# A change to a kernel

A Trainium2 kernel in Tile. Each change is traced through the code before it is run; then its result is given, and at the end why.

## The inputs

From the reference program:

~~~python
D_MODEL = 1024
BATCH = 1
SEQ = 512
DEPTH = 2
HEAD_DIM = 64
A_GROUPS = ((128, 1), (512, 4), (2048, 16))
A_HEADS_PER_GROUP = 4
A_HEADS = A_HEADS_PER_GROUP * len(A_GROUPS)
A_WIDTH = A_HEADS * HEAD_DIM
B_HEADS = D_MODEL // HEAD_DIM
B_WIDTH = B_HEADS * HEAD_DIM
N_A = DEPTH // 2
N_B = DEPTH - N_A
D_FF = 2816
CONV_W = 3
ROPE_DIM = HEAD_DIM // 4
ROPE_THETA = 500000.0
BLK = 128
EPS = 1e-6
NEG = -1e30
kernel_name = "yoco_dilated_fox_convffn_trunk"
_drawn_inputs = setup_inputs
def setup_inputs(seed: int = 0) -> dict:
    key = jax.random.key(seed)
    ks = jax.random.split(key, 14)
    def nrm(k, shape, fan_in):
        return jax.random.normal(k, shape, jnp.float32) * fan_in ** -0.5
    return {
        "x": jax.random.normal(ks[0], (BATCH, SEQ, D_MODEL), jnp.float32),
        "norm_gains": 1.0 + 0.05 * jax.random.normal(ks[1], (DEPTH, 4, D_MODEL), jnp.float32),
        "w_qkv_a": nrm(ks[2], (N_A, D_MODEL, 3 * A_WIDTH), D_MODEL),
        "w_o_a": nrm(ks[3], (N_A, A_WIDTH, D_MODEL), A_WIDTH),
        "w_q_b": nrm(ks[4], (N_B, D_MODEL, B_WIDTH), D_MODEL),
        "w_o_b": nrm(ks[5], (N_B, B_WIDTH, D_MODEL), B_WIDTH),
        "kv_norm": 1.0 + 0.05 * jax.random.normal(ks[6], (D_MODEL,), jnp.float32),
        "w_kvf": nrm(ks[7], (D_MODEL, 2 * B_WIDTH + B_HEADS), D_MODEL),
        "b_f": 3.0 + 0.5 * jax.random.normal(ks[8], (B_HEADS,), jnp.float32),
        "w_up": nrm(ks[9], (DEPTH, D_MODEL, 2 * D_FF), D_MODEL),
        "conv_w": nrm(ks[10], (DEPTH, CONV_W, 2 * D_FF), CONV_W),
        "conv_b": 0.01 * jax.random.normal(ks[11], (DEPTH, 2 * D_FF), jnp.float32),
        "w_down": nrm(ks[12], (DEPTH, D_FF, D_MODEL), D_FF),
    }
def setup_inputs(seed=0):
    import zlib
    import numpy as np
    out = dict(_drawn_inputs(seed))
    spreads = {}
    factors = {'conv_b': 4.734}
    for name, (base, spread) in spreads.items():
        noise = np.random.default_rng([zlib.crc32(name.encode()), seed]).standard_normal(out[name].shape)
        drawn = base * np.exp(spread * noise) if base else spread * noise
        out[name] = __import__('jax').numpy.asarray(drawn.astype(out[name].dtype))
    for name, factor in factors.items():
        out[name] = (out[name] * factor).astype(out[name].dtype)
    return out
~~~

## The kernel

This version passes the check below. Parts that the changes do not touch are left out, as marked.

~~~python
import itertools
from contextlib import ExitStack
import concourse.bass as bass
import concourse.tile as tile
from concourse import mybir
from concourse.masks import make_identity
from concourse._compat import with_exitstack
F32 = mybir.dt.float32
F32R = mybir.dt.float32r
BF16 = mybir.dt.bfloat16
AF = mybir.ActivationFunctionType
ALU = mybir.AluOpType
D = 1024
T = 512
# ... lines 15 to 20 left out
NEG = -1e30
BIG = 3.0e38
SEVEN = tuple(range(3, 22))
ND = NF // 2
# ... lines 25 to 27 left out
class Weights:
    def __init__(self, nc, new_raw, new_pair, pieces):
        self.nc, self.new_raw, self.new_pair, self.pieces = nc, new_raw, new_pair, pieces
        self.ahead, self.ahead_dma = 4, 2
        self.raw, self.ready, self.half_done = {}, {}, []
# ... lines 33 to 51 left out
        raw, pair = self.half_done[-1]
        self.nc.scalar.activation(pair[:, 1], raw, AF.Copy, scale=-1.0)
    def low(self):
        if self.half_done:
            raw, pair = self.half_done.pop()
            for s in HALVES[self.n_split < 2]:
                self.nc.vector.tensor_tensor(pair[:, 1, s], raw[:, s], pair[:, 0, s].bitcast(F32), ALU.subtract)
            if self.n_split in self.kept:
                self.kept[self.n_split] = raw
            self.ready[self.n_split] = (pair[:, 0], pair[:, 1])
            self.n_split += 1
    def take(self, k):
        self.load(self.n_split + k + self.ahead_dma)
        raws = [self.raw.pop(self.n_split + i) for i in range(k)]
        self.n_split += k
        return raws
    def low_added(self):
        if self.half_done:
            raw, pair = self.half_done.pop()
            self.nc.gpsimd.dma_start(pair[:, 1], raw, accum_op=ALU.add)
            self.ready[self.n_split] = (pair[:, 0], pair[:, 1])
            self.n_split += 1
# ... lines 74 to 76 left out
    def split(self, n):
        while self.n_split < min(n, len(self.pieces)):
            if self.n_split in self.added:
                self.high_added()
                continue
            self.high()
            self.low()
    def get(self):
        self.n_get += 1
        self.split(self.n_get + self.ahead - 1)
        return self.ready.pop(self.n_get - 1)
@with_exitstack
def trunk_kernel(ctx, tc, x, norm_gains, w_qkv_a, w_o_a, w_q_b, w_o_b, kv_norm, w_kvf, b_f,
                 w_up, conv_w, conv_b, w_down, rope, out):
    nc = tc.nc
    act, dve, pool, pe, sp = nc.scalar, nc.vector, nc.gpsimd, nc.tensor, nc.sync
    cst = ctx.enter_context(tc.tile_pool(name="cst", bufs=1))
    p8 = ctx.enter_context(tc.tile_pool(name="p8", bufs=16))
    p4 = ctx.enter_context(tc.tile_pool(name="p4", bufs=10))
    p2 = ctx.enter_context(tc.tile_pool(name="p2", bufs=8))
    sml = ctx.enter_context(tc.tile_pool(name="sml", bufs=6))
    psp = ctx.enter_context(tc.tile_pool(name="psp", bufs=8, space=bass.MemoryType.PSUM))
    def t8(shape, dt=F32, name="t8"):
        return p8.tile(shape, dt, tag="t8", name=name)
    def t4(shape, dt=F32, name="t4"):
        return p4.tile(shape, dt, tag="t4", name=name)
    def t2(shape, dt=F32, name="t2"):
        return p2.tile(shape, dt, tag="t2", name=name)
    def bank(shape, name="bank"):
        return psp.tile(shape, F32, tag="ps", name=name)
# ... lines 107 to 113 left out
    def add(f):
        pieces.append(f)
# ... lines 116 to 131 left out
        add(lambda raw, s=s: [(raw.rearrange("p (k c) -> p k c", k=2), cols(wqkv, 2 * s, 2, 1792, 512))])
    def add_rows(w, chunks):
        for kc in chunks:
            add(lambda raw, kc=kc: [(raw, w[kc * 128:(kc + 1) * 128, :])])
    def add_cols(w, c):
        add(lambda raw, c=c: [(raw.rearrange("p (k c) -> p k c", k=8), cols(w, 0, 8, c, 128))])
# ... lines 138 to 141 left out
    dT = [tc.dram_tile([ND, 128, 2048], F32, name=f"dT{l}") for l in range(2)]
    def add_ffn(l):
        starts.append(len(pieces))
# ... lines 145 to 155 left out
        add_rows(w_down[l], range(1, NF, 2))
    add_rows(w_o_a[0], range(6))
# ... lines 158 to 164 left out
        add(lambda raw, s=s: [(by_two(raw), values_cols(2 * s, 0))])
    for c in range(4):
        add_cols(w_kvf, c * 128)
    for s in range(2):
        add(lambda raw, s=s: [(by_two(raw), values_cols(4 + 2 * s, 1))])
    for c in range(4, 7):
        add_cols(w_kvf, c * 128)
    add_cols(w_q_b[0], 0)
# ... lines 173 to 179 stand in the diff
        if n >= 6:
            return t4([128, 1024], name="wraw")
        if n % 2 == 0:
            early.append(t8([128, 2, 1024], name="wearly"))
        return early[-1][:, n % 2]
    W = Weights(nc, new_raw, lambda: t8([128, 2, 1024], F32R, name="w"), pieces)
    W.kept = {v0: None, v0 + 1: None}
    W.added = {n + i for n in starts for i in range(2 * SEVEN[0])}
    ctx.enter_context(tc.manual_schedule())
    h = cst.tile([128, NB, D], F32, name="h")
    H2 = (slice(0, 512), slice(512, 1024))
    def load_x(b, i):
        sp.dma_start(h[:, b, H2[i]], xv[b * 128:(b + 1) * 128, H2[i]])
    def load_gain(src, name):
        t = t4([128, D], name=name)
        sp.dma_start(t, bass.AP(tensor=src.tensor, offset=src.offset, ap=[[0, 128], [1, D]]))
        return t
    g_rows = t2([8, 128], name="g0_rows")
    zero = t2([128, 512], BF16, name="zero")
# ... lines 199 to 201 left out
    warm = bank([128, 512], name="warm")
# ... lines 203 to 206 left out
    sp.dma_start(g_rows, norm_gains[0, 0].rearrange("(k p) -> k p", p=128))
# ... lines 208 to 218 left out
    sp.dma_start(rp, rope)
# ... lines 220 to 224 left out
    g0_ps = bank([128, 8], name="g0_ps")
# ... lines 226 to 230 left out
    pool.affine_select(mask0[:, 0:128], mask0[:, 0:128], pattern=[[1, 128]], compare_op=ALU.is_ge,
                       fill=NEG, base=0, channel_multiplier=-1)
    pool.affine_select(mask0[:, 128:256], mask0[:, 128:256], pattern=[[-1, 128]], compare_op=ALU.is_ge,
                       fill=NEG, base=0, channel_multiplier=1)
    def mm3(o, ah, al, bh, bl, first, last, shared=False):
        pe.matmul(o, ah, bh, start=first, stop=False, skip_group_check=shared)
        pe.matmul(o, ah, bl, start=False, stop=False, skip_group_check=shared)
        pe.matmul(o, al, bh, start=False, stop=last, skip_group_check=shared)
    def rstd_h(b, r=None):
        ss = small(1, "s1")
        junk = t2([128, D], BF16, name="junk")
# ... lines 242 to 254 left out
    class Mix:
        def __init__(self, gain):
            self.gain, self.st = gain, {}
        def half(self, b, n, hf, o):
            self.part(b, n, o, H2[hf], n == 1)
        def part(self, b, n, o, s, last):
            if n == 0:
                self.st[b] = (small(2, "ss"), t4([128, D], name="mix"), small(1, "sd"), small(1, "vr"))
            ss, m, sd, v = self.st[b]
            junk = t2([128, 512], BF16, name="junk")
# ... lines 265 to 267 left out
            elif n == 0:
# ... lines 269 to 272 left out
        def add(self, b, parts=(slice(0, D),), done=None):
            _, m, sd, _ = self.st.pop(b)
            r = small(1, "rs")
            dve.reciprocal(r, sd)
            for s in parts:
                dve.scalar_tensor_tensor(h[:, b, s], m[:, s], r, h[:, b, s], ALU.mult, ALU.add)
                if done is not None:
                    done(s)
    def new_xT(name):
        hi = [t8([128, 4, T], F32R, name=f"{name}h{i}") for i in range(2)]
        lo = [t8([128, 4, T], F32R, name=f"{name}l{i}") for i in range(2)]
        return hi, lo
    def transpose_in(b, xn, xT):
        pts = []
        for i in range(2):
            pt = bank([128, 4, 128], name="xt_ps")
            pts.append(pt)
            for k in range(4):
                pe.transpose(pt[:, k, :], xn[:, (4 * i + k) * 128:(4 * i + k + 1) * 128], ident)
            s = slice(b * 128, b * 128 + 128)
            hi, lo = xT[0][i], xT[1][i]
            act.copy(hi[:, :, s], pt)
            dve.tensor_tensor(lo[:, :, s], pt, hi[:, :, s].bitcast(F32), ALU.subtract)
# ... lines 296 to 300 left out
        for kc in range(KD):
            bh, bl = xs(xT, kc, s)
            mm3(o[:, s], wh[:, kc, :], wl[:, kc, :], bh, bl, kc == 0, kc == KD - 1)
    ALL, LO, HI = slice(0, 512), slice(0, 256), slice(256, 512)
    class Proj:
        def __init__(self, KC, R, get_act):
            self.KC, self.R, self.get_act = KC, R, get_act
            self.w, self.banks, self.done = {}, {}, set()
        def weight(self, kc):
            while len(self.w) <= kc:
                self.w[len(self.w)] = W.get()
            return self.w[kc]
        def step(self, kc, b, hf):
            ah, al = self.get_act(kc)
            w = self.weight(kc)
            s = slice(b * 128, b * 128 + 128)
            if kc == 0:
                self.banks[b, hf] = bank([128, 512], name="acc")
            mm3(self.banks[b, hf], ah[:, s], al[:, s], w[0][:, H2[hf]], w[1][:, H2[hf]], kc == 0, kc == self.KC - 1)
        def both(self, kc, b):
            if (kc, b) not in self.done:
                self.done.add((kc, b))
                for hf in range(2):
                    self.step(kc, b, hf)
        def finish(self, bd, ahead, hook=None):
            n = self.KC - self.R
            if hook is None:
                for kc in range(n):
                    for b in range(NB):
                        self.both(kc, b)
                    self.w[kc] = None
            else:
                self.weight(n - 1)
                for b in range(NB):
                    if b == 2:
                        hook()
                    for kc in range(n):
                        self.both(kc, b)
            for b in range(NB):
                for hf in range(2):
                    for i in range(self.R):
                        if b == 0 and hf == 0:
                            W.ahead = ahead + self.R - i
                        self.step(n + i, b, hf)
                    bd.half(b, hf, hf, self.banks[b, hf])
            W.ahead = 4
    class Boundary:
        order = (0, 1, 2, 3)
        narrow = False
        def __init__(self, gain_mix, gain_next, name):
            self.mix, self.gain_next, self.name = Mix(gain_mix), gain_next, name
            self.xn, self.r, self.pts = {}, {}, {}
            self.xT = None
        def half(self, i, n, hf, o):
            b = self.order[i]
            self.mix.half(b, n, hf, o)
            if n == 0:
                if i >= 2:
                    self.transpose(self.order[i - 2])
                if i >= 1:
                    self.norm(self.order[i - 1])
                if i >= 2:
                    self.keep(self.order[i - 2])
            else:
                self.mix.add(b)
        def norm(self, b):
            self.r[b] = rstd_h(b)
            self.xn[b] = normed(b, self.r[b], by_half(self.gain_next))
        def transpose(self, b):
            if self.xT is None:
                self.xT = new_xT(self.name)
                self.low = t8([128, 2, 4, 256], name="xlow")
            self.pts[b] = transpose_in(b, self.xn.pop(b), self.xT)
        def keep(self, b):
            pts, s = self.pts.pop(b), slice(b % 2 * 128, b % 2 * 128 + 128)
            if b < 2:
                for i, pt in enumerate(pts):
                    act.copy(self.low[:, i, :, s], pt)
                return
            if b == 2:
                self.high = t8([128, 2, 4, 256], name="xsum")
            dve.tensor_tensor(self.high[:, 0, :, s], pts[0], self.low[:, 0, :, s], ALU.subtract)
            dve.tensor_tensor(self.high[:, 1, :, s], pts[1], self.high[:, 0, :, s], ALU.subtract)
        def sums(self):
            x, y = self.low, self.high
            dve.tensor_tensor(x[:, 0], x[:, 0], y[:, 1], ALU.subtract)
            dve.tensor_tensor(x[:, 1], x[:, 1], y[:, 1], ALU.subtract)
    class SharedBoundary(Boundary):
# ... lines 389 to 392 left out
        def half(self, i, n, hf, o):
            b = self.order[i]
            self.mix.half(b, n, hf, o)
            if (i, n) == (3, 0):
                self.transpose(self.order[1], lambda: self.norm(self.order[2]))
            elif n == 0 and i >= 1:
                self.norm(self.order[i - 1])
            if n == 1:
                self.mix.add(b)
            if (i, n) == (2, 1):
                self.transpose(self.order[0])
        def norm(self, b):
            self.r[b] = rstd_h(b)
            self.xn[b] = xn = t4([128, D], name="xn")
            dve.tensor_scalar(xn, h[:, b, :], self.r[b], None, ALU.mult)
        def transpose(self, b, later=None):
            if self.xT is None:
                self.xT = new_xT(self.name)
                self.nT = [t8([128, 4, T], name=f"nT{i}") for i in range(2)]
                self.kept = t8([128, 2, 2, 4, 128], name="xkept")
                self.xf = {}
            xn, s = self.xn.pop(b), slice(b * 128, b * 128 + 128)
            pts, xfs = [], []
            for i in range(2):
                pt = bank([128, 4, 128], name="xt_ps")
                for k in range(4):
                    pe.transpose(pt[:, k, :], xn[:, (4 * i + k) * 128:(4 * i + k + 1) * 128], ident)
                xf = self.kept[:, b - 2, i] if b >= 2 else t2([128, 4, 128], name="xf")
                dve.tensor_tensor(xf, pt, self.gains[:, 4 * i:4 * i + 4, None].to_broadcast([128, 4, 128]), ALU.mult)
                pts.append(pt)
                xfs.append(xf)
            for i, xf in enumerate(xfs):
                hi, lo = self.xT[0][i][:, :, s], self.xT[1][i][:, :, s]
                act.copy(hi, xf)
                dve.tensor_tensor(lo, xf, hi.bitcast(F32), ALU.subtract)
            if later is not None:
                later()
            for i, pt in enumerate(pts):
                act.copy(self.nT[i][:, :, s], pt)
            if b < 2:
                self.xf[b] = xfs
        def sums(self, b):
# ... lines 435 to 439 left out
        def split_sum(self, t, src, dst):
            hi, lo = t[:, 0][dst], t[:, 1][dst]
            act.copy(hi, src)
            dve.tensor_tensor(lo, src, hi.bitcast(F32), ALU.subtract)
        def split_early(self, n):
            t = t8([128, 2, 4, 256], F32R, name="xs")
            for b in range(2):
                self.split_sum(t, self.xf[b][1 if n == 1 else 0], (slice(None), slice(None), slice(b * 128, b * 128 + 128)))
# ... lines 448 to 452 left out
        def split_late(self, i):
            t = t8([128, 2, 4, 256], F32R, name="xs")
            hi, lo = (t[:, q].rearrange("p k (b t) -> p b k t", b=2) for q in range(2))
            src = self.kept[:, :, i]
            act.copy(hi, src)
            dve.tensor_tensor(lo, src, hi.bitcast(F32), ALU.subtract)
            return t
        def second(self, xT, kc):
            n, g = self.nT[kc // 4][:, kc % 4, :], self.gains[:, 8 + kc:9 + kc]
            hi, lo = xs(xT, kc, ALL)
            act.activation(hi, n, AF.Identity, scale=g)
            dve.scalar_tensor_tensor(lo, n, g, hi.bitcast(F32), ALU.mult, ALU.subtract)
    class Final:
        order = (2, 3, 0, 1)
        narrow = True
        def __init__(self, gain_mix):
            self.mix = Mix(gain_mix)
        def out(self, b):
            self.mix.add(b, H2, lambda s: sp.dma_start(outv[b * 128:(b + 1) * 128, s], h[:, b, s]))
        def half(self, i, n, hf, o):
            self.mix.half(self.order[i], n, hf, o)
            if n and i != 2:
                self.out(self.order[i])
        def part(self, b, n, o, s):
            self.mix.part(b, n, o, s, n == 2)
            if n != 1:
                self.out(b if n else self.order[2])
    def first_products(bd, n):
        bd.norm(3)
        outs = [bank([128, T], name="first") for _ in range(n)]
        ws = []
        for i, o in enumerate(outs):
            ws.append(W.get())
            feat_mm(ws[i], bd.xT, o, LO)
            if i == 0:
                bd.transpose(2)
                bd.keep(2)
            if i == 2:
                bd.transpose(3)
                bd.keep(3)
        for w, o in zip(ws, outs):
            feat_mm(w, bd.xT, o, HI)
        return outs
    def load_conv(l):
        rows = t2([44, 4, 128], name="cv_rows")
        for j in range(3):
            sp.dma_start(rows[:, j, :], conv_w[l, j].rearrange("(c p) -> c p", p=128))
        sp.dma_start(rows[:, 3, :], conv_b[l].rearrange("(c p) -> c p", p=128))
        return rows
    def conv_columns(rows):
        pc = bank([128, 4, 44], name="cv_ps")
        for j in range(4):
            pe.transpose(pc[:, j, :], rows[:, j, :], ident[:44, :44])
        cp = sml.tile([128, 4, 44], F32, tag="conv", name="conv", bufs=2)
        dve.tensor_copy(cp, pc)
        return cp
    def down_sums(pairs, place, queue, lag, behind):
        live, n = [], len(pairs)
        for i in range(n + lag + behind):
            if i < n:
                l, j = pairs[i]
                a, b = place()
                live.append((a, b))
                r = w_down[l][j * 256:j * 256 + 256, :].rearrange("(c p) d -> c p d", p=128)
                sp.dma_start(a, r[0])
                sp.dma_start(b[:, 0:512], r[1, :, 512:1024])
                sp.dma_start(b[:, 512:1024], r[1, :, 0:512])
# ... lines 520 to 522 left out
                dve.tensor_tensor(a[:, 512:1024], b[:, 0:512], a[:, 512:1024], ALU.subtract)
                dve.tensor_tensor(b[:, 0:512], b[:, 0:512], a[:, 0:512], ALU.subtract)
                dve.tensor_tensor(b[:, 512:1024], b[:, 512:1024], b[:, 0:512], ALU.subtract)
            i -= lag + behind
            if i >= 0:
                l, j = pairs[i]
# ... lines 529 to 534 stand in the diff
            out = dT[l][j].rearrange("p (q d) -> p q d", q=4)
            for cols_ in (slice(0, 256), slice(256, 512)):
                t = t4([128, 4, 256], name="dsums")
                sp.dma_start(t[:, 0:2], r[0][:, :, cols_])
                for q in range(2):
                    sp.dma_start(t[:, 2 + q], r[1][:, 1 - q, cols_])
                yield
                dve.tensor_tensor(t[:, 0], t[:, 1], t[:, 0], ALU.subtract)
                dve.tensor_tensor(t[:, 1], t[:, 2], t[:, 1], ALU.subtract)
                yield
                dve.tensor_tensor(t[:, 2], t[:, 2], t[:, 0], ALU.subtract)
                dve.tensor_tensor(t[:, 3], t[:, 3], t[:, 2], ALU.subtract)
                kept.append((out[:, :, cols_], t))
                yield
                yield
    def in_one():
        t = t8([128, 2, 1024], name="dsums")
        return t[:, 0], t[:, 1]
    def in_two():
        return [t4([128, 1024], name="dsums") for _ in range(2)]
    def ffn(l, bd, cp, nxt, ahead):
        hD = tc.dram_tile([NF, 128, T], F32, name="hD")
        sD = tc.dram_tile([ND, 128, 256], F32, name="sD")
        hc = {}
        def first_tap(bb, i, ps, ch):
            act.activation(bb[:, i, :], ps, AF.Identity, bias=cp[:, 3, ch:ch + 1], scale=cp[:, 2, ch:ch + 1])
        def other_taps(bb, i, ps, ch):
            for n in (1, 2):
                dve.scalar_tensor_tensor(bb[:, i, n:], ps[:, :T - n], cp[:, 2 - n, ch:ch + 1], bb[:, i, n:],
# ... lines 564 to 571 left out
        def last_products():
            for c, bb in gated:
                hc[c] = t2([128, T], name="hc")
                dve.tensor_tensor(hc[c], bb[:, 0, :], bb[:, 1, :], ALU.mult)
            gated.clear()
            for c in sorted(hc):
                pool.dma_start(hD[c], hc.pop(c))
        def product():
            if gated:
                c, bb = gated.pop()
                hc[c] = t2([128, T], name="hc")
                pool.tensor_tensor(hc[c], bb[:, 0, :], bb[:, 1, :], ALU.mult)
                if c - 1 in hc:
                    pool.dma_start(hD[c - 1], hc.pop(c - 1))
        def glu(c, bb):
            act.activation(bb[:, 0, :], bb[:, 0, :], AF.Gelu_apprx_tanh)
            gated.append((c, bb))
        def post(c, banks):
            product()
# ... lines 591 to 593 left out
        def split_sums():
            src = {"T1": bd.high[:, 0], "T2": bd.high[:, 1], "T3": bd.low[:, 0], "T4": bd.low[:, 1]}
            bd.low = bd.high = None
            for X, parts in ((XB, (("T2", HI), ("T4", LO))), (XA, (("T3", HI), ("T1", LO)))):
                X += [t8([128, 4, T], F32R, name="xsh"), t8([128, 4, T], F32R, name="xsl")]
                for name, s in parts:
                    t = src.pop(name)
                    act.copy(X[0][:, :, s], t)
                    dve.tensor_tensor(X[1][:, :, s], t, X[0][:, :, s].bitcast(F32), ALU.subtract)
                    del t
                    yield
        halves = {}
        def seven_weights(c):
            r0, r1 = W.take(2)
            a = t8([128, 2, 512], F32R, name="wa")
            act.copy(a[:, 0], r0[:, 0:512])
            yield
            act.activation(a[:, 1], r0[:, 0:512], AF.Copy, scale=-1.0)
            pool.dma_start(a[:, 1], r0[:, 0:512], accum_op=ALU.add)
            yield
            b = t8([128, 2, 1024], F32R, name="w")
            act.copy(b[:, 0], r1)
            yield
            act.activation(b[:, 1], r1, AF.Copy, scale=-1.0)
            pool.dma_start(b[:, 1], r1, accum_op=ALU.add)
            w = halves[c] = {}
# ... lines 620 to 622 left out
            yield
# ... lines 624 to 627 left out
            u = t8([128, 2, 1024], F32R, name="w")
            act.copy(u[:, 0], sb)
            yield
            dve.tensor_tensor(r0[:, 512:1024], r1[:, 0:512], sb[:, 0:512], ALU.subtract)
            v = t8([128, 2, 1024], F32R, name="w")
            act.copy(v[:, 0], r0)
# ... lines 634 to 636 left out
            yield
            dve.tensor_tensor(u[:, 1], sb, u[:, 0].bitcast(F32), ALU.subtract)
            del u, sb
            yield
            dve.tensor_tensor(v[:, 1], r0, v[:, 0].bitcast(F32), ALU.subtract)
        gens = {}
        def step(c, n=1):
# ... lines 644 to 647 left out
            for _ in range(n):
                next(gens[c], None)
        acts, one, two, raws, later2 = {}, {}, {}, {}, {}
        H = slice(0, 512), slice(512, 1024)
        a11, s1_, s3_, s2_ = (slice(i * 256, i * 256 + 256) for i in range(4))
# ... lines 653 to 717 left out
        def product_of(o, a, q, w, c, bp, first=False):
# ... lines 719 to 727 left out
        def combine_one(bp):
            a, b, c, d = db[bp, 0], db[bp, 1], db[bp + 2, 0], db[bp + 2, 1]
            p1, u, u3 = (t2([128, 512], name="dsum") for _ in range(3))
# ... lines 731 to 740 left out
        def p_12(j, bp, part=slice(0, 512)):
# ... lines 742 to 829 left out
        W.ahead = 2 * S0 - 3
        first = first_products(bd, 4)
        xT = bd.xT
        W.ahead = 1
# ... lines 834 to 836 left out
        for _ in split_sums():
# ... lines 838 to 844 left out
        beside = sums_beside(kept, (l, ND - 1), (1, 8 + l))
        before = 1, first[2:4]
# ... lines 847 to 941 left out
        W.ahead = 4
# ... lines 943 to 954 left out
    def reorder(i, *blocks):
        for b in blocks:
            for part in range(2):
                src = by_fourth(xT[part][i][:, :, b * 128:b * 128 + 128])
# ... lines 959 to 986 left out
    def softmax(g, b, hd, s, mask, p):
        keep = st[:, g, b] if g else st0[:, b]
# ... lines 989 to 1034 left out
    def factors():
# ... lines 1036 to 1049 left out
        hi, lo = (parts[:, :, i].rearrange("p r g c -> p g r c") for i in range(2))
# ... lines 1051 to 1119 left out
    W.ahead = 1
# ... lines 1121 to 1134 left out
        for hi, lo, o, g in parts:
            act.activation(hi, o, AF.Copy, scale=g)
        for hi, lo, o, g in parts:
            dve.scalar_tensor_tensor(lo, o, g, hi.bitcast(F32), ALU.mult, ALU.subtract)
    def x0(b, i):
# ... lines 1140 to 1177 left out
    same = cst.tile([128, 4], F32, name="same")
# ... lines 1179 to 1201 left out
    W.ahead = 4
    qk_post(0, 3, qk_banks[3])
    sums = down_sums([(1, 6), (1, 7)], in_two, [sp], 1, 3)
# ... lines 1205 to 1268 left out
    rows = load_conv(0)
    grow = t2([16, 128], name="g_rows")
    sp.dma_start(grow[0:8, :], kv_norm.rearrange("(k p) -> k p", p=128))
    sp.dma_start(grow[8:16, :], norm_gains[1, 0].rearrange("(k p) -> k p", p=128))
    gcol = sml.tile([128, 16], F32, tag="gcol", name="gcol", bufs=1)
    cp = []
    def late():
        combine(2, 0)
        combine(2, 1)
        cp.append(conv_columns(rows))
        pg = bank([128, 16], name="g_ps")
        pe.transpose(pg, grow, ident[:16, :16])
        dve.tensor_copy(gcol, pg)
    bd = Boundary(load_gain(norm_gains[0, 1], "gain01"), load_gain(norm_gains[0, 2], "gain02"), "xb")
    Proj(6, 4, lambda kc: (OT[kc // 2][:, 0, kc % 2, :], OT[kc // 2][:, 1, kc % 2, :])).finish(bd, 4, late)
    wf = t2([128, 8, 16], name="wf")
    sp.dma_start(wf, w_kvf[:, 2048:2064].rearrange("(k p) c -> p k c", p=128))
# ... lines 1286 to 1290 left out
    for q in range(4):
        sp.dma_start(bfc[32 * q:32 * q + 16], b_f.rearrange("(p o) -> p o", o=1))
    bd2 = SharedBoundary(load_gain(norm_gains[0, 3], "gain03"), gcol, "xk")
    def values(banks, w, s, blocks):
        for b in blocks:
            for k in range(2):
                kc = 2 * s + k
                ah, al = xs(bd2.xT, kc, slice(b * 128, b * 128 + 128))
                mm3(banks[b], ah, al, w[0][:, k, :], w[1][:, k, :], kc == 0, kc == KD - 1, True)
    def value_weight():
        return [t.rearrange("p (k c) -> p k c", k=2) for t in W.get()]
    wv, va, p1 = [], {}, {}
    def first_value(b):
        if not wv:
            W.ahead = 1
            wv.extend([value_weight(), value_weight()])
        va[b] = bank([128, 512], name="v_ps")
        for s in (0, 1):
            values(va, wv[s], s, (b,))
        p1[b] = t2([128, 512], name="vp1")
        act.copy(p1[b], va[b])
    bd2.early = lambda: first_value(bd2.order[0])
    ffn(0, bd, cp[0], bd2, 4)
# ... lines 1314 to 1316 left out
    def keys(c):
        o = bank([128, T], name="k_ps")
        feat_mm(W.get(), bd2.xT, o, ALL)
        keep_keys(c, o)
    def keep_keys(c, o):
        if c % 2 == 0:
            kst[c // 2] = t8([128, 4, T], F32R, name=f"kst{c // 2}")
        hi, lo = key_parts(c)
        act.copy(hi, o)
        dve.tensor_tensor(lo, o, hi.bitcast(F32), ALU.subtract)
    def gates():
        fo = bank([128, 128], name="f_ps")
        for kc in range(KD):
# ... lines 1330 to 1332 left out
        zt = t2([128, 4, 128], name="z")
        z, u, e, lg = (zt[:, i] for i in range(4))
        act.activation(z, fo, AF.Identity, bias=bfc)
        yield
# ... lines 1337 to 1339 left out
        yield
# ... lines 1341 to 1345 left out
        yield
        dve.tensor_tensor(e, e, u, ALU.mult)
        dve.tensor_tensor(lg, lg, e, ALU.subtract)
        zz, one = t2([16, T], name="zz"), t2([16, T], name="one")
        pool.memset(one, 1.0)
        for q in range(4):
            r = slice(32 * q, 32 * q + 16)
            dve.tensor_tensor(zz[:, q * 128:q * 128 + 128], z[r], lg[r], ALU.subtract)
        yield
        c = t2([16, T], name="c8")
# ... lines 1356 to 1359 left out
        pool.dma_start(cd, c)
        yield
    Vt = {}
    def keep_values(hf, b, o):
        if hf not in Vt:
            Vt[hf] = t8([128, 4, 512], name=f"Vt{hf}")
        (act.copy if b % 2 else dve.tensor_copy)(Vt[hf][:, b, :], o)
# ... lines 1367 to 1378 stand in the diff
        x, y, d0 = cks[j]
        for i, (dst, src) in enumerate(((d0, x), (y[:, :, 384:], x), (y[:, :, 256:384], y), (x[:, :, 384:], x))):
            pool.affine_select(dst, src[:, :, i * 128:i * 128 + 128], pattern=[[0, 2], [-1, 128]],
                               compare_op=ALU.is_ge, fill=NEG, base=0, channel_multiplier=1)
            yield
    def row_ck(j, i, hh):
        x, y, d0 = cks[j]
# ... lines 1386 to 1390 left out
    def q_part(j, i):
        if j >= 8:
            return
        if i == 0:
            qps[j] = (bank([128, T], name="q_ps"), [t.rearrange("p (k c) -> p k c", k=8) for t in W.get()])
        o, (wh, wl) = qps[j]
        for kc in (2 * i, 2 * i + 1):
            bh, bl = xs(xTq, kc, ALL)
            mm3(o, wh[:, kc, :], wl[:, kc, :], bh, bl, kc == 0, kc == KD - 1)
    def query_parts(j):
        return [qT[j // 2][:, j % 2, i, :] for i in range(2)]
    def q_high(j):
        if j >= 8:
            return
        if j % 2 == 0:
            qT[j // 2] = t8([128, 2, 2, T], F32R, name="qst")
        act.copy(query_parts(j)[0], qps[j][0])
    def q_low(j):
        if j >= 8:
            return
        hi, lo = query_parts(j)
        dve.tensor_tensor(lo, qps.pop(j)[0], hi.bitcast(F32), ALU.subtract)
    first, second = bd2.order[:2], bd2.order[2:]
    gate = gates()
    def add_rows_to(raw, kc, hf):
        pool.dma_start(by_two(raw), values_cols(kc, hf), accum_op=ALU.add)
    def split_raw(raw):
        w = t8([128, 2, 1024], F32R, name="w")
        act.copy(w[:, 0], raw)
        dve.tensor_tensor(w[:, 1], raw, w[:, 0].bitcast(F32), ALU.subtract)
        return by_two(w[:, 0]), by_two(w[:, 1])
    W.ahead = 1
# ... lines 1423 to 1425 left out
    first_value(first[1])
    wv += [value_weight(), value_weight()]
    wv[0] = wv[1] = None
    bd2.norm(second[1])
    W.split(W.n_split + 2)
    t3 = [t4([128, 1024], name="wraw") for _ in range(2)]
    for s in range(2):
        sp.dma_start(by_two(t3[s]), values_cols(2 * s, 1))
        add_rows_to(t3[s], 4 + 2 * s, 1)
    values(va, wv[2], 2, first)
    bd2.transpose(second[0])
    values(va, wv[3], 3, first)
    wv.clear()
    ko, kw = {}, {}
    def key_half(c, half):
        if c not in ko:
            ko[c], kw[c] = bank([128, T], name="k_ps"), W.get()
        feat_mm(kw[c], bd2.xT, ko[c], half)
    key_half(0, HI)
    bd2.transpose(second[1])
    bd2.sums(second[0])
    key_half(1, HI)
    W.split(W.n_split + 1)
# ... lines 1449 to 1451 left out
    W.split(W.n_split + 1)
# ... lines 1453 to 1455 left out
    bd2.sums(second[1])
    bd2.split_early(1)
    keys(2)
    next(gate)
# ... lines 1460 to 1464 left out
    def sums_mm(o, S, w, s, bp):
        t = slice(bp * 128, bp * 128 + 128)
        for k in range(2):
            kc = 2 * s + k
            mm3(o, S[:, 0, kc, t], S[:, 1, kc, t], w[0][:, k, :], w[1][:, k, :], kc == 0, False, True)
    vb, vc, vd = {}, {}, {}
    def all_sums(o, S, ws):
        for s in range(2):
            for bp in range(2):
                if s == 0:
                    o[bp] = bank([128, 512], name="v_ps")
# ... lines 1476 to 1484 left out
    next(gate)
# ... lines 1486 to 1490 left out
    def combine_values(bp):
        b, c, d, p = vb[bp], vc[bp], vd[bp], p1.pop(2 + bp)
        u, u3 = (t2([128, 512], name="vsum") for _ in range(2))
# ... lines 1494 to 1496 left out
        act.copy(u3, c)
        dve.tensor_tensor(d, d, u3, ALU.subtract)
    w22 = [value_weight(), value_weight()]
    for bp in range(2):
        vb[bp] = bank([128, 512], name="v_ps")
        for s in range(2):
            sums_mm(vb[bp], S2, w2[s], s, bp)
        combine_values(bp)
# ... lines 1505 to 1510 stand in the diff
        for s in range(2):
            t = slice(bp * 128, bp * 128 + 128)
            for k in range(2):
                kc = 2 * s + k
                mm3(vb[bp], S4[:, 0, kc, t], S4[:, 1, kc, t], w22[s][0][:, k, :], w22[s][1][:, k, :], False, False, True)
# ... lines 1516 to 1518 left out
    W.ahead = 2
    W.split(W.n_split + 1)
    for bp in range(2):
        for s in range(2):
            for k in range(2):
                kc = 4 + 2 * s + k
                ah, al = xs(bd2.xT, kc, slice(bp * 128, bp * 128 + 128))
# ... lines 1526 to 1531 stand in the diff
            for i in range(4):
                q_part(0, i)
                if i == 0:
                    next(gate)
                if i == 1:
                    next(down1)
# ... lines 1538 to 1540 left out
        if c < 6:
            W.split(W.n_split + 1)
            for kc in range(4 * c - 16, 4 * c - 12):
                if kc % 4 == 0:
                    for part, name in zip(xTq, ("xqh", "xql")):
                        part.append(t8([128, 4, T], F32R, name=f"{name}{kc // 4}"))
                bd2.second(xTq, kc)
        if c < 6:
            next(gate)
        if c == 6:
            next(down1)
    next(down1)
    load_ck(0)
    prob, whole = {}, {}
    def f_scores(j, i0):
        if i0 == 0:
            o = [bank([128, 2, 256], name="s_ps") for _ in range(2)]
            s = [[o[hh][:, i] for hh in range(2)] for i in range(2)]
        else:
            s = [[bank([128, T], name="s_ps") for _ in range(2)] for _ in range(2)]
        q, k = query_parts(j), key_parts(j)
        for i in range(2):
            nn = max((i0 + i + 1) * 128, 256)
            qs = slice((i0 + i) * 128, (i0 + i + 1) * 128)
            for n, (a, b) in enumerate(((0, 0), (1, 0), (0, 1))):
                for hh in range(2):
                    rows = slice(64 * hh, 64 * hh + 64)
                    pe.matmul(s[i][hh][:, :nn], q[a][rows, qs], k[b][rows, :nn], start=n == 0, stop=n == 2)
        return s
    def f_exp(j, i, s):
# ... lines 1571 to 1576 stand in the diff
        for hh in range(2):
            out, src = p[:, hh, :n], s[hh][:, :n]
            if i == 1:
                out, src = (t.rearrange("p (b c) -> p b c", c=128) for t in (out, src))
            dve.tensor_tensor_reduce(out, src, row_ck(j, i, hh), -0.125, BIG, ALU.add, ALU.min, nm[:, hh:hh + 1])
            act.activation(p[:, hh, :n], p[:, hh, :n], AF.Exp, bias=nm[:, hh:hh + 1], scale=-1.0,
                           accum_out=ls[:, hh:hh + 1])
        prob[j, i] = (p, ls)
    def f_norm(j, i):
        n = (i + 1) * 128
        p, ls = prob[j, i]
        rl = small(2, "rl")
        dve.reciprocal(rl, ls)
        for hh in range(2):
            dve.tensor_scalar(p[:, hh, :n], p[:, hh, :n], rl[:, hh:hh + 1], None, ALU.mult)
    pT = {}
    def f_transpose(j, i):
        p, _ = prob.pop((j, i))
        for hh in range(2):
            if i >= 2 or hh == 0:
                o = bank([128, 4, 128], name="pT_ps")
                t = t2([128, 4, 128], name="pT")
            k0 = (i + 1) * hh if i < 2 else 0
            for k in range(i + 1):
                pe.transpose(o[:, k0 + k, :], p[:, hh, k * 128:(k + 1) * 128], ident)
            if i >= 2 or hh == 1:
# ... lines 1603 to 1609 stand in the diff
        o = ops[j]
        for k in range(i + 1):
            for hh in range(2):
                hd = 2 * j + hh
                pe.matmul(o[64 * hh:64 * hh + 64, i * 128:(i + 1) * 128],
# ... lines 1615 to 1629 stand in the diff
        r = w_down[l][j * 256:j * 256 + 256, :].rearrange("(c p) d -> c p d", p=128)
        pool.dma_start(a, r[0])
        pool.dma_start(b[:, 0:512], r[1, :, 512:1024])
        pool.dma_start(b[:, 512:1024], r[1, :, 0:512])
        yield
        dve.tensor_tensor(a[:, 0:512], a[:, 512:1024], a[:, 0:512], ALU.subtract)
        yield
        dve.tensor_tensor(a[:, 512:1024], b[:, 0:512], a[:, 512:1024], ALU.subtract)
        yield
        dve.tensor_tensor(b[:, 0:512], b[:, 0:512], a[:, 0:512], ALU.subtract)
        dve.tensor_tensor(b[:, 512:1024], b[:, 512:1024], b[:, 0:512], ALU.subtract)
# ... lines 1641 to 1648 stand in the diff
        if i == 0:
            W.split(W.n_get + 1)
    act.activation(small(1, "sd"), eps_t, AF.Exp)
    for _ in fill_ck(0):
        pass
    next(down1)
# ... lines 1655 to 1665 stand in the diff
        ready = range(2) if j == 7 else ()
        for i in ready:
            f_exp(j, i, s[i])
        if j:
# ... lines 1670 to 1676 stand in the diff
            if i not in ready:
                f_exp(j, i, s[i])
            if (j, i) == (7, 2):
                W.low()
            if i:
# ... lines 1682 to 1690 stand in the diff
        if j < 6:
            W.high()
            q_part(j + 2, 0)
        else:
            if j == 6:
                W.high()
            fill_out(1)
        q_low(j + 1)
        if j == 6:
            W.low()
        for i in range(2):
# ... lines 1702 to 1707 stand in the diff
        for i in (2, 3):
            if j < 6:
# ... lines 1710 to 1732 stand in the diff
_OUTS = [((1, 512, 1024), "float32")]
def _rope_table():
    import numpy as np
    inv = np.float32(500000.0) ** (-np.arange(0, 16, 2, dtype=np.float32) / np.float32(16))
    ang = np.arange(T, dtype=np.float32)[:, None] * inv.astype(np.float32)[None, :]
# ... lines 1738 to 1742 left out
def kernel(**inputs):
# ... lines 1744 to 1751 left out
    for name, a in vals:
        arrays[f"in_{name}_dram"] = a
        args.append(nc.dram_tensor(f"in_{name}_dram", a.shape, _mybir.dt.from_np(a.dtype), kind="ExternalInput").ap())
    for i, (shape, dtype) in enumerate(_OUTS):
        dt = _mybir.dt.from_np(_np.dtype(dtype))
        args.append(nc.dram_tensor(f"out_{i}_dram", shape, dt, kind="ExternalOutput").ap())
# ... lines 1758 to 1761 left out
~~~

## The check

Each version is built for the chip and then run in the instruction-level simulator with its race detector on. The run must end, and the outputs must be finite and agree with the reference within bounds. A version can fail by a data race, a semaphore race, a deadlock, NaN or inf, wrong values, a read of memory that it has not written, or a refusal by the build. The simulator fills memory that was never written with NaN and refuses most reads of bytes that still belong to an earlier tile. Tile gives a tile its slot at its first write; tiles of one tag take their slots in the order in which the code first writes them, while other ready work may be reordered; a deadlock over slots is found when the kernel is built.

## Change 1, to the kernel above

~~~diff
--- before.py
+++ after.py
@@ -173,7 +173,22 @@
     add_cols(w_kvf, 7 * 128)
     for c in range(1, 8):
         add_cols(w_q_b[0], c * 128)
-    add_rows(w_o_b[0], range(8))
+    wT = tc.dram_tile([4, 128, 2048], F32, name="wT")
+    def out_rows(kc):
+        return w_o_b[0][kc * 128:(kc + 1) * 128, :]
+    def add_first(p):
+        add(lambda raw: [(raw[:, 0:512], out_rows(2 * p)[:, 0:512]), (raw[:, 512:1024], wT[p, :, 1536:2048])])
+    def add_second(p):
+        add(lambda raw: [(raw, wT[p, :, 0:1024])])
+    for p in range(3):
+        add_first(p)
+    for p in range(3):
+        add_second(p)
+    add_first(3)
+    add_second(3)
+    for p in (0, 2):
+        add(lambda raw, p=p: [(raw[:, i * 512:i * 512 + 512], wT[p + i, :, 1024:1536]) for i in range(2)])
+    add_rows(w_o_b[0], range(1, 8, 2))
     add_ffn(1)
     early = []
     def new_raw(n):
@@ -529,6 +544,19 @@
                 for q, t in enumerate(live[i]):
                     queue[min(i, len(queue) - 1)].dma_start(dT[l][j, :, q * 1024:q * 1024 + 1024], t)
             yield
+    def out_sums(p):
+        t = t8([128, 2, 2, 512], name="dsums")
+        for k in range(2):
+            sp.dma_start(t[:, k].rearrange("p q d -> p (q d)"), out_rows(2 * p + k))
+        (b11, b12), (b21, b22) = ((t[:, k, 0], t[:, k, 1]) for k in range(2))
+        yield
+        dve.tensor_tensor(b11, b11, b12, ALU.add)
+        dve.tensor_tensor(b12, b12, b22, ALU.add)
+        yield
+        dve.tensor_tensor(b22, b11, b22, ALU.add)
+        dve.tensor_tensor(b21, b22, b21, ALU.add)
+        sp.dma_start(wT[p], t.rearrange("p k q d -> p (k q d)"))
+        yield
     def sums_beside(kept, *pairs):
         for l, j in pairs:
             r = w_down[l][j * 256:j * 256 + 256, :].rearrange("(c p) (q d) -> c p q d", p=128, q=2)
@@ -1367,12 +1395,15 @@
     cd = tc.dram_tile([16, T], F32, name="cd")
     xTq = [], []
     cks = {}
+    first_blocks = []
     def load_ck(j):
         if j >= 8:
             return
         s = cd[2 * j:2 * j + 2, :]
         x, y = (t4([128, 2, T], name="ck") for _ in range(2))
-        cks[j] = x, y, t2([128, 2, 128], name="ck0")
+        if not first_blocks:
+            first_blocks.append(t2([128, 2, 2, 128], name="ck0"))
+        cks[j] = x, y, first_blocks[0][:, j % 2]
         for t, n in ((x, T), (y, 384)):
             sp.dma_start(t[:, :, :n], bass.AP(tensor=s.tensor, offset=s.offset, ap=[[0, 128], [T, 2], [1, n]]))
     def fill_ck(j):
@@ -1505,6 +1536,9 @@
     del w2, S2
     w4 = [split_raw(raw) for raw in chain]
     del chain
+    early_sums = [out_sums(p) for p in range(2)]
+    for g in early_sums:
+        next(g)
     for b in first:
         keep_values(0, b, va[b])
     for bp in range(2):
@@ -1526,6 +1560,9 @@
                 mm3(vc[bp], ah, al, w4[s][0][:, k, :], w4[s][1][:, k, :], False, False, True)
         keep_values(0, bp, vc[bp])
     del w4
+    for g in early_sums:
+        next(g)
+        next(g)
     down1 = down_sums([(1, j) for j in range(2)], in_two, [pool, sp], 1, 1)
     for c in range(4, 8):
         if c == 7:
@@ -1571,6 +1608,8 @@
         n = (i + 1) * 128
         if i != 1:
             whole[0] = t4([128, 2 * T], name="prob")
+        if i == 0:
+            whole[1] = whole[0]
         p = whole[0][:, 256 * (i == 1):]
         p = p[:, :2 * n].rearrange("p (h c) -> p h c", h=2)
         nm, ls = small(2, "nm"), small(2, "ls")
@@ -1603,7 +1642,6 @@
                 act.copy(t[:, :k0 + i + 1], o[:, :k0 + i + 1])
             pT[j, i, hh] = t[:, k0:k0 + i + 1]
     ops = {}
-    OTb = {}
     def f_pv(j, i):
         if i == 0:
             ops[j] = bank([128, T], name="o_ps")
@@ -1615,15 +1653,77 @@
                           Vt[hd // 8][:, k, (hd % 8) * 64:(hd % 8) * 64 + 64], pT[j, i, hh][:, k, :],
                           start=k == 0, stop=k == i)
         del pT[j, i, 0], pT[j, i, 1]
+    oX, oS, oK, oC = {}, {}, {}, {}
+    def rows_of(o):
+        return o.rearrange("p (b r t) -> p r b t", b=2, r=2)
+    def halves(t):
+        return t.rearrange("p (b t) -> p b t", b=2)
+    def lower(eng, t, idx, src):
+        eng.tensor_tensor(t[:, 1, idx], src, t[:, 0, idx].bitcast(F32), ALU.subtract)
     def f_out_high(j):
-        o = ops[j]
+        p, o = j // 2, ops[j]
         if j % 2 == 0:
-            OTb[j // 2] = t8([128, 2, 2, T], F32R, name=f"OTb{j // 2}")
-        t = OTb[j // 2]
-        act.copy(t[:, 0, j % 2, :], o)
-    def f_out_low(j):
-        o, t = ops.pop(j), OTb[j // 2]
-        dve.tensor_tensor(t[:, 1, j % 2, :], o, t[:, 0, j % 2, :].bitcast(F32), ALU.subtract)
+            oK[p] = t8([128, 2, 4, 256], F32R, name="ok")
+            oX[p] = t2([128, 2, 256], name="ox")
+            act.copy(oX[p].rearrange("p r (b t) -> p r b t", b=2), rows_of(o))
+            act.copy(oK[p][:, 0, 0], oX[p][:, 1])
+        else:
+            oC[p] = t8([128, 2, 3, 256], F32R, name="oc")
+            act.copy(oC[p][:, 0, 1:3].rearrange("p r (b t) -> p r b t", b=2), rows_of(o))
+    def f_out_sums(j, spare):
+        p, o = j // 2, ops.pop(j)
+        x0, x1 = oX[p][:, 0], oX[p][:, 1]
+        oS[j] = spare
+        if j % 2 == 0:
+            pool.tensor_tensor(spare, x1, x0, ALU.subtract)
+            lower(pool, oK[p], 0, x1)
+            return
+        dve.tensor_tensor(halves(x0), halves(x0), rows_of(o)[:, 0], ALU.subtract)
+        dve.tensor_tensor(x1, x1, x0, ALU.subtract)
+        dve.tensor_tensor(halves(spare), rows_of(o)[:, 1], halves(x1), ALU.subtract)
+        lo, hi = (oC[p][:, i, 1:3].rearrange("p r (b t) -> p r b t", b=2) for i in (1, 0))
+        dve.tensor_tensor(lo, rows_of(o), hi.bitcast(F32), ALU.subtract)
+    def f_out_split(j, eng):
+        p, t = j // 2, oS.pop(j)
+        if j % 2 == 0:
+            act.copy(oK[p][:, 0, 1], t)
+            lower(eng, oK[p], 1, t)
+        else:
+            z = oX.pop(p)
+            act.copy(oK[p][:, 0, 2:4], z)
+            act.copy(oC[p][:, 0, 0], t)
+            lower(eng, oK[p], slice(2, 4), z)
+            lower(eng, oC[p], 0, t)
+    wts, ob = {}, {}
+    FORMS = {"a": (0, 0, 0), "c": (1, 1, 512), "d": (2, 1, 0), "b": (3, 0, 512)}
+    def product(o, t, idx, bp, w, c, first=False):
+        x = slice(bp * 128, bp * 128 + 128)
+        mm3(o, t[:, 0, idx, x], t[:, 1, idx, x], w[0][:, c:c + 512], w[1][:, c:c + 512], first, False, True)
+    def sums_products(bp, p, names):
+        for n in names:
+            idx, q, c = FORMS[n]
+            if (p, q) not in wts:
+                wts[p, q] = W.get()
+            if p == 0:
+                ob[bp, n] = bank([128, 512], name="acc")
+            product(ob[bp, n], oK[p], idx, bp, wts[p, q], c, p == 0)
+    def combine_out(bp):
+        a, b, c, d = (ob[bp, n] for n in "abcd")
+        p1, u, u3 = (t2([128, 512], name="vsum") for _ in range(3))
+        act.copy(p1, a)
+        dve.tensor_tensor(u, b, p1, ALU.subtract)
+        dve.tensor_tensor(c, c, u, ALU.subtract)
+        act.copy(u3, c)
+        dve.tensor_tensor(b, d, u, ALU.add)
+        dve.tensor_tensor(d, d, u3, ALU.subtract)
+    oT, oB = [], []
+    def last_products(bp, n):
+        for p in range(4):
+            if n == "c":
+                c = p % 2 * 512
+                product(ob[bp, n], oC[p], 1, bp, oT[p // 2], c)
+            else:
+                product(ob[bp, n], oC[p], *((2, bp, oB[p], 0) if n == "a" else (0, bp, oB[p], 512)))
     def sums_between(l, j):
         t = t8([128, 2, 1024], name="dsums")
         a, b = t[:, 0], t[:, 1]
@@ -1641,8 +1741,7 @@
         yield
         pool.dma_start(dT[l][j].rearrange("p (q d) -> p q d", q=2), t)
         yield
-    po = Proj(8, 4, lambda kc: (OTb[kc // 2][:, 0, kc % 2, :], OTb[kc // 2][:, 1, kc % 2, :]))
-    fill = [(kc, b) for b in range(2) for kc in range(4)]
+    fill = [(0, 0, "ab"), (0, 1, "ab"), (0, 2, "ab"), (0, 0, "cd"), (1, 0, "ab"), (1, 1, "ab"), (1, 2, "ab")]
     W.ahead, W.ahead_dma = 1, 1
     for i in range(3):
         q_part(1, i)
@@ -1655,11 +1754,16 @@
     def fill_out(n):
         for _ in range(n):
             if fill:
-                po.both(*fill.pop(0))
-    steps = iter(())
+                sums_products(*fill.pop(0))
+    sums = []
+    def beside():
+        for g in sums:
+            next(g, None)
     for j in range(8):
         if j % 2:
-            steps = sums_between(1, 2 + j // 2)
+            sums.append(sums_between(1, 2 + j // 2))
+        elif j in (2, 4):
+            sums.append(out_sums(1 + j // 2))
         if j == 4:
             W.ahead_dma = 2
         s = f_scores(j, 0) + f_scores(j, 2)
@@ -1670,7 +1774,7 @@
             for i in range(4):
                 f_pv(j - 1, i)
         load_ck(j + 1)
-        next(steps, None)
+        beside()
         for i in range(4):
             if (j, i) == (7, 2):
                 W.high()
@@ -1682,9 +1786,9 @@
                 f_norm(j, i - 1)
             if i == 2 and j:
                 f_out_high(j - 1)
+        f_norm(j, 3)
         if j:
-            f_out_low(j - 1)
-        f_norm(j, 3)
+            f_out_sums(j - 1, whole[1][:, 768:])
         q_part(j + 1, 3)
         q_high(j + 1)
         fills = fill_ck(j + 1) if j < 7 else iter(())
@@ -1702,6 +1806,8 @@
             next(fills, None)
             next(fills, None)
             f_transpose(j, i)
+        if j:
+            f_out_split(j - 1, pool)
         if j < 6:
             W.negate()
             W.low_added()
@@ -1710,23 +1816,72 @@
                 q_part(j + 2, i - 1)
             elif (j, i) != (6, 3):
                 fill_out(1)
-            next(steps, None)
+            beside()
             if (j, i) == (5, 3):
                 W.high()
                 W.low()
             f_transpose(j, i)
-        next(steps, None)
+            if j == 7:
+                W.split(W.n_split + 1)
+        beside()
+    W.split(W.n_split + 1)
     fill_out(1)
     for i in range(4):
         f_pv(7, i)
     f_out_high(7)
+    beside()
+    f_out_sums(7, t2([128, 256], name="os"))
+    f_out_split(7, dve)
+    W.ahead_dma = 2
+    rows = load_conv(1)
+    bd = Boundary(load_gain(norm_gains[1, 1], "gain11"), load_gain(norm_gains[1, 2], "gain12"), "xc")
     fill_out(1)
-    next(steps, None)
-    f_out_low(7)
-    W.ahead, W.ahead_dma = 4, 2
-    cp = conv_columns(load_conv(1))
-    bd = Boundary(load_gain(norm_gains[1, 1], "gain11"), load_gain(norm_gains[1, 2], "gain12"), "xc")
-    po.finish(bd, 4)
+    W.split(W.n_split + 1)
+    for p in (1, 2):
+        sums_products(0, p, "cd")
+    W.split(W.n_split + 1)
+    sums_products(0, 3, "abcd")
+    W.split(W.n_split + 1)
+    combine_out(0)
+    for p in range(3):
+        sums_products(1, p, "cd")
+    W.split(W.n_split + 2)
+    bd.mix.half(0, 0, 1, ob[0, "d"])
+    sums_products(1, 3, "abcd")
+    wts.clear()
+    W.split(W.n_split + 2)
+    combine_out(1)
+    oT += [W.get() for _ in range(2)]
+    last_products(0, "c")
+    oB += [W.get() for _ in range(4)]
+    bd.mix.half(0, 1, 0, ob[0, "c"])
+    bd.mix.add(0)
+    last_products(0, "a")
+    bd.mix.half(1, 0, 0, ob[0, "a"])
+    bd.norm(0)
+    last_products(0, "b")
+    bd.mix.half(1, 1, 1, ob[0, "b"])
+    bd.mix.add(1)
+    W.split(W.n_get + 1)
+    bd.transpose(0)
+    bd.mix.half(2, 0, 1, ob[1, "d"])
+    last_products(1, "c")
+    oT.clear()
+    bd.keep(0)
+    bd.norm(1)
+    bd.mix.half(2, 1, 0, ob[1, "c"])
+    bd.mix.add(2)
+    W.split(W.n_get + 2)
+    last_products(1, "a")
+    bd.transpose(1)
+    bd.mix.half(3, 0, 0, ob[1, "a"])
+    bd.norm(2)
+    last_products(1, "b")
+    bd.keep(1)
+    bd.mix.half(3, 1, 1, ob[1, "b"])
+    bd.mix.add(3)
+    cp = conv_columns(rows)
+    W.ahead = 4
     ffn(1, bd, cp, Final(load_gain(norm_gains[1, 3], "gain13")), 0)
 _INS = ["x", "norm_gains", "w_qkv_a", "w_o_a", "w_q_b", "w_o_b", "kv_norm", "w_kvf", "b_f",
         "w_up", "conv_w", "conv_b", "w_down"]
~~~

### Trace

1. Hunks in order.
- H1: eight `w_o_b` pieces become 14; new DRAM tile `wT` [4,128,2048].
- H2: `out_sums(p)`: t8 tile, four DVE adds, store to `wT[p]`.
- H3: `ck0` becomes one t2 tile with halves `j % 2`.
- H4, H5: `out_sums(0)`, `out_sums(1)` stepped before the key loop.
- H6: `whole[1]` keeps the i == 0 prob tile.
- H7: `OTb` removed.
- H8: `oK`, `oC` (t8), `oX` (t2), `f_out_sums`, `f_out_split`, products, `combine_out`, banks `ob`.
- H9 to H13: new `fill`, `beside()`, `out_sums(2)`, `out_sums(3)` at j = 2, 4.
- H14: hand-written tail replaces `po.finish`.

2. Algebra of the weights. Let B11, B12 be the column halves of row chunk 2p and B21, B22 those of chunk 2p+1. After `out_sums`, `wT[p]` holds:
- cols 0:512: q0 = B11+B12
- 512:1024: q1 = B12+B22
- 1024:1536: q2 = `b22 + b21`, with `b22` already updated, = B11+B12+B22+B21
- 1536:2048: q3 = B11+B12+B22

The first piece is [B11 | q3] and the second is [q0 | q1]. `oT` holds q2, and `oB` holds [B21 | B22].

3. Algebra of the activations. `rows_of` splits tokens as (b r t), so r = 0 is blocks 0 and 2, and r = 1 is blocks 1 and 3. Write X0, X1 for chunk 2p and Y0, Y1 for chunk 2p+1.
- `oK` idx0 = X1, idx1 = X1−X0, idx2 = S = X0−Y0, idx3 = X1−X0+Y0 = X1−S.
- `oC` idx0 = Y1−X1+X0−Y0, idx1 = Y0, idx2 = Y1.

4. Products by `FORMS`.
- a = X1·B11
- c = (X1−X0)(B12+B22)
- d = S(B11+B12)
- b = (X1−S)(B11+B12+B22)

`combine_out` sets u = b−a, c' = c−u, b' = d+u, d' = d−c'.

5. Expected results, each expanded.
- `ob["a"]` = X1B11 + Y1B21. This is r = 1, half 0, and `bd.mix.half(1, 0, 0, ob[0, "a"])` places it so.
- `ob["b"]`: u = X1B12 + X1B22 − S·q3, so b' = X1B12 + X1B22 − S·B22. Adding (Y1−X1+S)B22 gives X1B12 + Y1B22, which is block 1, half 1. It matches.
- `ob["d"]` is handed over as block 0, half 1, and should be X0B12+Y0B22. c' = −X0(B12+B22) + S·q3, so d' = S·q0 − c' = X0B12 + X0B22 − S·B22 = X0B12 + Y0B22. It matches.
- `ob["c"]` = c' + Y0·q2 = X0B11 − Y0·q3 + Y0·q3 + Y0B21 = X0B11+Y0B21, which is block 0, half 0. It matches.

All signs close.

6. Written-bits after DVE writes into `b`, `c`. Each bank opens with `first = p == 0` and writes all 512 columns on 128 partitions. The Trainium skill, "PSUM — Partial Sum Buffer", states that VectorE writes leave the bits alone. `last_products` without start therefore adds onto the DVE values. Every p == 0 call comes first for its (bp, name): fills 1, 4 and 5, then `range(3)` for (1,"cd"). Each DVE line in `combine_out` has one PSUM input, because `p1`, `u` and `u3` are SBUF.

7. Weight order. The gets are q = 0 for p = 0, 1, 2, then (0,1). The tail gets (1,1), (2,1), then "abcd" at p = 3 gets (3,0) and then (3,1), then `oT` ×2 and `oB` ×4. This equals the `add` order in H1.

8. Is `wT` stored before it is loaded?
- p = 0, 1 are finished in H5.
- p = 2 starts at j = 2 and gets four `beside()` calls in that trip, with three needed.
- p = 3 is finished likewise within j = 4.
- `add_first(3)` is the seventh piece after the last query piece. That query piece is got at j = 5, with `ahead_dma` at most 2, so its load comes later.
- `add_first(2)` is three pieces after q7 and is loaded around j = 3 to 5, after j = 2.

The load function itself is left out. By the printed counts each read follows its store.

9. Fill timing against `oK`.
- j = 6 makes two fills, (0,0) and (0,1).
- j = 7 makes three: (0,2,"ab"), (0,0,"cd"), (1,0,"ab").
- (0,2,"ab") reads `oK[2]` idx 0 and idx 3, and it is issued by the `fill_out(1)` that follows `fills = fill_ck(...)` at j = 7.
- idx 3 of p = 2 is written by `f_out_split(5, pool)`, called at j = 6, so it is in place.
- At j = 6 the second fill reads `oK[1]`, split at j = 4.

No read precedes its write.

10. Pool operands. `pool.tensor_tensor(spare, x1, x0)` and `lower(pool, ...)` touch only `oX`, `spare` and `oK`/`oC`, all SBUF. The PSUM source `rows_of(o)` appears only on act and dve. Pool writing the F32R outputs `oK`/`oC` is new. The Trainium skill does not say whether that is allowed.

11. `spare = whole[1][:, 768:]`. i = 0 uses columns 0:256 and i = 1 uses 256:768, so 768:1024 is free and 256 wide. It is written in `f_out_sums` and read in `f_out_split` of the same trip.

12. `ck0` halves. `fill_ck(j+1)` writes half (j+1)%2 while trip j reads half j%2. The tile is 1 KiB and fits t2.

13. PSUM slots, 8 in tag "ps".
- At j = 7's scores, `ob[0,a]` and `ob[0,b]` are held and `f_scores` takes 2+4 = 6, which makes 8.
- `ops[6]` needs a ninth. `ready = range(2)` consumes the first two score banks before `f_pv(6)`, which frees them.
- In the late part of j = 7, `ob` grows to 4 and then to 6, with the scores and `ops[6]` already released. `pT_ps` for i = 3 takes 2 in turn, giving 8 at most.
- Then `ops[7]` makes 7.
- (1,"cd") comes after `f_out_sums(7)`, so all 8 are held by `ob`.
- `bd.mix.half` releases `ob[0,d]`, then `c` and `a`, before `bd.transpose(0)` asks for 2. `conv_columns` was moved to the end.

The count holds.

14. t2 slots, 8. At j = 7's end the live tiles are four `pT` for i = 0, 1, 2 (1+1+2), two for i = 3, and `oX[3]`, which is 7. `ck0` is dead after the last `f_exp(7)`. For j < 7 `ck0` stays live, giving 8 on trips where `oX` spans the end. At odd j the tiles are 6 `pT` + `oX` + `ck0` = 8, exactly full. In the tail the live tiles are `oX[3]` and `os`, then `rows`, three `vsum` and `junk`.

15. t8 slots, 16.
- Tail at `sums_products(0, 3, "abcd")`: `oK` 4 + `oC` 4 + `wts` 8 = 16.
- The splits counted from j = 7 are 2+1+1+1+1 before `combine_out(0)`.
- Gets through j = 7 reach first0..2 and second0 (4 pieces). The two in-loop splits and the one after the loop give second1, second2, first3 (7).
- At `f_out_high(7)` this is 7 + `oK` 4 + `oC` 4, plus `Vt[1]` until `f_pv(7)`, which comes earlier, plus the `sums_between` tile, stored at the next `beside()`. The total is 16 with first0 and first1, whose last reads come earlier, so 14 are live.
- The next three `W.split(W.n_split + 1)` make second3, `oT0` and `oT1`, so 10 pairs + 8 = 18.
- Which tiles free by then? first0, first1, first2 end with (1,p,"ab"). The last of these is the `fill_out(1)` just before those splits, so 3 slots free and the count is 15.
- The (1, 0..2, "cd") products free second0..2 and `oK[0..2]` before the `split + 2` that follows them.

The tail fits. Mid-loop, at j = 6 and 7, the live tiles are `kst`, `qT`, `Vt[1]`, `oK` up to 4, `oC` up to 3, pairs up to 5 and `dsums`, about 15 to 16. `xTq` has died by j = 6. At j = 4 and 5 the tiles are `xTq` 4, `Vt` 1 to 2, `kst` 2, `qT` 1, `oK`/`oC` 4 to 5, pairs 2 and `dsums` 1, about 15 to 17. `W.high` is left out, so this total cannot be closed exactly.

16. Weighing. The algebra, write-before-read order, PSUM operands and bank count all close. The open risks are the t8 count at j = 4 and 5, the exactly full t2 tag, and the Pool F32R writes. A recount at the start of j = 5 gives `xTq` 4, `Vt[1]` 1, `kst` 2, `qT[2]` 1, `oK[0..1]` 2, `oC[0..1]` 2, pairs 1 to 2 and `dsums` 1, which is 14 to 15. `oK[2]` and `qT[3]` follow at j = 5 while `kst[2]` and `qT[2]` die after `f_scores(5)`, so it may just fit. The riskiest new access is accumulation onto DVE-written `c`, closed by `p == 0` opening each full bank. The forecast is a pass, with a slot deadlock as the main alternative.

Verdict before the run: it passes the check (chance of passing: 62 in 100).

### Result

The version passed the check. It also gave the right result on a Trainium2 chip.

## Why change 1 passed

A near version deadlocked:

~~~text
DeadlockException: Deadlock detected!
Tile wsum_9255 (needed by I-9257, InstTensorTensor from kernel.py::654) is waiting for a slot of tag 't4' of pool 'p4' (bufs=10); all of that tag's slots are held by bb_9153, dsums_9131, gain13_8642, wraw_8917, wraw_8940, wraw_8943, wraw_9084, wraw_9087, wraw_9218, wraw_9221.
If the tiles on a line above must be live at the same time, raise bufs= for their tag or give some of them another tag.
  line 1913, in kernel: with _tile.TileContext(nc) as tc:
~~~

From that version to this one:

~~~diff
--- before.py
+++ after.py
@@ -1833,5 +1833,5 @@
     f_out_sums(7, t2([128, 256], name="os"))
     f_out_split(7, dve)
-    W.ahead_dma = 3
+    W.ahead_dma = 2
     rows = load_conv(1)
     bd = Boundary(load_gain(norm_gains[1, 1], "gain11"), load_gain(norm_gains[1, 2], "gain12"), "xc")
~~~

The place where the near version broke is tag `t4` (`bufs=10`) inside `ffn(1, ...)`. The rule comes from the code and the message: when all slots of a tag are held by tiles that cannot be released first, the build deadlocks.

The tail sets `W.ahead_dma` just before `load_conv(1)`, and no printed line changes it afterwards. `W.take` runs `self.load(self.n_split + k + self.ahead_dma)`, and `new_raw` returns `t4([128, 1024], name="wraw")`. Each step of look-ahead therefore holds one more `t4` slot.

`W.ahead_dma = 2` keeps the value of the removed `W.ahead, W.ahead_dma = 4, 2`, and of `if j == 4: W.ahead_dma = 2`. The unchanged `ffn` code runs with the look-ahead it had before.

The near version differs only in `W.ahead_dma = 3`. Its message lists `bb_9153`, `dsums_9131`, `gain13_8642` and seven `wraw` tiles: 3 + 7 = 10. `wsum_9255` needs an eleventh slot. `gain13` and `bb` place this inside `ffn(1, ...)`, and line 654 of the message, less the 15 + 13 = 28 lines that the first two hunks add, is line 626 of the listing, among the left-out lines 624 to 627 of `seven_weights`. With 2, likely six `wraw` are held and `wsum` takes the tenth slot; no run prints that count. The deadlock was found at build, so that version gave no program. This version gave the right result on a Trainium2 chip.

The trace in hindsight. The forecast was right, but the trace never counted `t4` or followed `W.ahead_dma = 2` into `W.take`, the place where the near version broke. Steps 2 to 7 (algebra, written-bits, piece order) and 13 (banks) carried the forecast and recount correctly.

Step 15 is false in "`xTq` has died by j = 6": `q_part(j + 1, 3)` at j = 6 is `q_part(7, 3)`, which reads kc 6 and 7. Its "`oK`/`oC` 4 to 5" is 3 to 5, since `oC[1]` is first written during j = 4. Its tail count of "`wts` 8 = 16" still includes first0 to first2, whose last reads, the (1, p, "ab") fills, come before `sums_products(0, 3, "abcd")`. Step 12 is false in "The tile is 1 KiB": `t2([128, 2, 2, 128], name="ck0")` holds 512 float32 values, 2 KiB per partition, which still fits `t2`.

Steps 8, 15 and 16 rested on the left-out `load` and `high`. The build and chip run settle the t8 count, the full t2 tag and the Pool F32R writes.

To carry over. When a change rewrites a line that sets a prefetch depth such as `W.ahead_dma`, follow the value into the later code that inherits it. Count the tag that the prefetched tiles take (`t4` here) against its `bufs`, not only the tags that get new tiles.
